# A change to a kernel

A Trainium2 kernel in Tile. Each change is traced through the code before it is run; then its result is given, and at the end why.

## The inputs

From the reference program:

~~~python
D_MODEL = 2048
BATCH = 1
SEQ = 256
DEPTH = 1
RET_HEADS = 4
RET_QK_DIM = 64
RET_V_DIM = 128
RET_WIDTH = RET_HEADS * RET_V_DIM
RET_CHUNK = 128
RET_COLS = 2 * RET_HEADS * RET_QK_DIM + 2 * RET_WIDTH
RWKV_HEADS = 8
RWKV_HEAD_DIM = 64
RWKV_WIDTH = RWKV_HEADS * RWKV_HEAD_DIM
RWKV_DECAY_RANK = 96
RWKV_A_RANK = 96
RWKV_GATE_RANK = 256
RWKV_GN_EPS = 64e-5
RWKV_COLS = 3 * RWKV_WIDTH + RWKV_DECAY_RANK + RWKV_A_RANK + RWKV_GATE_RANK
MOBA_HEADS = 8
MOBA_HEAD_DIM = 128
MOBA_WIDTH = MOBA_HEADS * MOBA_HEAD_DIM
MOBA_BLOCK = 256
MOBA_TOPK = 3
MOBA_Q_CHUNK = 32
MOBA_COLS = 3 * MOBA_WIDTH
NEG_INF = -1e30
MIX_WIDTH = RET_WIDTH + RWKV_WIDTH + MOBA_WIDTH
IN_COLS = RET_COLS + RWKV_COLS + MOBA_COLS
D_FF = 5632
CONV_WIDTH = 3
NORM_EPS = 1e-6
kernel_name = "hybrid_retention_rwkv7_moba_convffn_trunk"
_drawn_inputs = setup_inputs
def setup_inputs(seed: int = 0) -> dict:
    key = jax.random.key(seed)
    ks = jax.random.split(key, 24)
    D, L = D_MODEL, DEPTH
    f32 = jnp.float32
    def nrm(k, shape, scale):
        return jax.random.normal(k, shape, f32) * scale
    ratio = (jnp.arange(RWKV_WIDTH, dtype=f32) / (RWKV_WIDTH - 1)) ** 0.85
    return {
        "x": nrm(ks[0], (BATCH, SEQ, D), 1.0),
        "c": nrm(ks[1], (BATCH, D), 1.0),
        "w_in": nrm(ks[2], (L, D, IN_COLS), D ** -0.5),
        "w_out": nrm(ks[3], (L, MIX_WIDTH, D), MIX_WIDTH ** -0.5),
        "rwkv_mu": jax.random.uniform(ks[4], (L, RWKV_COLS), f32),
        "rwkv_w0": (-6.5 + 5.0 * ratio)[None, :] + nrm(ks[5], (L, RWKV_WIDTH), 0.1),
        "rwkv_w_up": nrm(ks[6], (L, RWKV_DECAY_RANK, RWKV_WIDTH), 0.1 * RWKV_DECAY_RANK ** -0.5),
        "rwkv_a0": nrm(ks[7], (L, RWKV_WIDTH), 0.1),
        "rwkv_a_up": nrm(ks[8], (L, RWKV_A_RANK, RWKV_WIDTH), RWKV_A_RANK ** -0.5),
        "rwkv_g_up": nrm(ks[9], (L, RWKV_GATE_RANK, RWKV_WIDTH), RWKV_GATE_RANK ** -0.5),
        "rwkv_k_k": 0.85 + nrm(ks[10], (L, RWKV_WIDTH), 0.05),
        "rwkv_k_a": 1.0 + nrm(ks[11], (L, RWKV_WIDTH), 0.05),
        "rwkv_r_k": -0.04 + nrm(ks[12], (L, RWKV_HEADS, RWKV_HEAD_DIM), 0.1),
        "rwkv_ln_w": 1.0 + nrm(ks[13], (L, RWKV_WIDTH), 0.05),
        "rwkv_ln_b": nrm(ks[14], (L, RWKV_WIDTH), 0.02),
        "w_ffn_up": nrm(ks[15], (L, D, 2 * D_FF), D ** -0.5),
        "ffn_conv_w": nrm(ks[16], (L, CONV_WIDTH, 2 * D_FF), CONV_WIDTH ** -0.5),
        "ffn_conv_b": nrm(ks[17], (L, 2 * D_FF), 0.02),
        "w_ffn_down": nrm(ks[18], (L, D_FF, D), D_FF ** -0.5),
        "w_ada": nrm(ks[19], (L, D, 6 * D), 0.5 * D ** -0.5),
        "b_ada": nrm(ks[20], (L, 6 * D), 0.02),
        "norm_mix": 1.0 + nrm(ks[21], (L, D), 0.05),
        "norm_ffn": 1.0 + nrm(ks[22], (L, D), 0.05),
        "norm_final": 1.0 + nrm(ks[23], (D,), 0.05),
    }
def setup_inputs(seed=0):
    import zlib
    import numpy as np
    out = dict(_drawn_inputs(seed))
    spreads = {}
    factors = {'rwkv_w_up': 64.0,
     'rwkv_a0': 8.0,
     'rwkv_k_k': 200.0,
     'rwkv_k_a': 8.0,
     'rwkv_ln_w': 64.0,
     'rwkv_ln_b': 200.0,
     'ffn_conv_b': 27.508,
     'norm_mix': 3.893,
     'norm_ffn': 10.114}
    for name, (base, spread) in spreads.items():
        noise = np.random.default_rng([zlib.crc32(name.encode()), seed]).standard_normal(out[name].shape)
        drawn = base * np.exp(spread * noise) if base else spread * noise
        out[name] = __import__('jax').numpy.asarray(drawn.astype(out[name].dtype))
    for name, factor in factors.items():
        out[name] = (out[name] * factor).astype(out[name].dtype)
    return out
~~~

## The kernel

This version passes the check below. Parts that the changes do not touch are left out, as marked.

~~~python
import math
import numpy as np
import concourse.bass as bass
import concourse.tile as tile
from concourse import mybir
F32 = mybir.dt.float32
F32R = mybir.dt.float32r
I32 = mybir.dt.int32
AF = mybir.ActivationFunctionType
OP = mybir.AluOpType
AX = mybir.AxisListType
T = 256
D = 2048
NF = 16
DFF = 5632
NP = DFF // 128
EPS = 1e-6
GN_EPS = 64e-5
S_TILES = [12, 13, 14, 15, 4, 5, 6, 7]
W_TILES = [0, 1, 2, 3, 8, 9, 10, 11]
R_TILES = list(range(16, 28))
M_TILES = list(range(28, 52))
VISITS = (28, 12, 14)
UP_BEGUN = (22, 8, 4)
def spread(*lists):
    keyed = [((i + 0.5) / len(a), n, x) for n, a in enumerate(lists) for i, x in enumerate(a)]
    return [x for _, _, x in sorted(keyed, key=lambda v: v[:2])]
def weight_order():
    order = {}
    def build(m, visits, nk):
        left = {}
        out = []
        for t, ks in visits:
            n = left.get(t, nk)
            left[t] = n - len(ks)
            part = (3 if left[t] == 0 else 0) if n == nk else (2 if left[t] == 0 else 1)
            out += [(t, k, k == ks[0], k == ks[-1], part) for k in ks]
        assert not any(left.values())
        order[m] = out
    out, done = [], {}
    def visit(t, upto):
        a = done.get(t, 0)
        done[t] = upto
        if upto > a:
            part = 3 if upto - a == NF else 0 if a == 0 else 2 if upto == NF else 1
            out.extend((t, k, k == a, k == upto - 1, part) for k in range(a, upto))
    for f in range(4):
        out += [(t, f, f == 0, False, 3) for t in S_TILES] + [(t, f, f == 0, f == 3, 0) for t in W_TILES]
    for t in W_TILES:
        done[t] = 4
    others = R_TILES + M_TILES
    n1, m2, m3 = VISITS
    phases = [[(t, 4) for t in spread(others[:12], others[12:n1])],
              spread([(t, 8) for t in others[n1:]], [(t, 8) for t in others[:m2]]),
              [(t, 12) for t in W_TILES + others[:m3]]]
    for g, visits in enumerate(phases):
        for i in range(4):
            f = 4 * g + 4 + i
            n = len(visits)
            for t, k in visits[n * i // 4:n * (i + 1) // 4]:
                visit(t, k)
            out += [(t, f, False, f == NF - 1, 3) for t in S_TILES]
    for t in W_TILES + others:
        visit(t, NF)
    order["in"] = out
    K = lambda a, b: list(range(4 * a, 4 * b))
    early, rest = K(0, 1) + K(2, 3), K(3, 4)
    build("out", [(t, early) for t in range(8)] + [(t, early + rest) for t in range(8, NF)]
          + [(t, rest + K(1, 2)) for t in range(8)] + [(t, K(1, 2)) for t in range(8, NF)], NF)
    pairs = []
    n = 0
    for b in UP_BEGUN:
        pairs.append(list(range(n, n + b)))
        n += b
    v = [(t, K(0, g + 1)) for g in range(3) for i in pairs[g] for t in (i, NP + i)]
    whole = list(range(n, NP))
    last = spread(*pairs) + whole
    for i in last:
        g = next((g for g in range(3) if i in pairs[g]), -1)
        v += [(t, K(g + 1, 4)) for t in (i, NP + i)]
    build("up", v, NF)
    build("down", [(t, last) for t in range(NF)], NP)
    return order, {i: n for n, i in enumerate(last)}
ORDER, RANK = weight_order()
VEC = {}
# ... lines 86 to 91 left out
NVEC = _n
CST = {}
_n = 0
for _name, _w in (("ident", 128), ("mean", 1), ("one", 1), ("sel", 2), ("d16", 2), ("par", 2), ("blk", 128),
                  ("mask", 256), ("ndist", 256)):
    CST[_name] = (_n, _w)
    _n += _w
NCST = _n
def constants():
    c = np.zeros((128, NCST), np.float64)
    p = np.arange(128)[:, None]
    i = np.arange(128)[None, :]
    def put(name, a):
        o, w = CST[name]
        c[:, o:o + w] = a
    put("ident", p == i)
    put("blk", p // 64 == i // 64)
    same = p // 32 == i // 32
    put("mask", np.concatenate([same & (p < i), same & (p <= i)], 1))
    own = np.where(p >= i, -(p - i), -1e30)
    put("ndist", np.concatenate([-(128 + p - i), own], 1))
    put("mean", 1.0 / D)
    put("one", 1.0)
    put("sel", p // 64 == np.arange(2)[None, :])
    put("d16", (p % 32) // 16 == np.arange(2)[None, :])
    put("par", p % 2 == np.arange(2)[None, :])
    dec = np.zeros((128, 4, 256))
    j = np.arange(128)[:, None]
    t = np.arange(256)[None, :]
    for h in range(4):
        lg = math.log1p(-(2.0 ** (-5 - h)))
        dec[:, h] = np.where(t >= j, np.exp(lg * np.maximum(t - j, 0)), 0.0) * 64 ** -0.5
    return c.astype(np.float32), dec.reshape(128, -1).astype(np.float32)
ADA = {"mix_shift": 0, "mix_gain": 16, "g1": 32, "ffn_shift": 48, "ffn_gain": 64, "g2": 80}
RAWB, EXTRA, CONVB, AHEAD = 3, 2, 3, 2
LATE_ADA = (16, 4, 4, 2, 0, 7, 9, 6)
EARLY = 6
WAITS = (8, 20, 24)
TASKS = 5
LEAD = ((112, 0), (145, 8), (152, 6), (164, 4), (172, 3), (186, 1))
def trunk(tc, A):
    nc = tc.nc
    V, S, PE, G = nc.vector, nc.scalar, nc.tensor, nc.gpsimd
    from contextlib import ExitStack
    ctx = ExitStack()
    def pool(name, bufs, **kw):
        return ctx.enter_context(tc.tile_pool(name=name, bufs=bufs, **kw))
    const = pool("const", 1)
    arena = pool("arena", 30)
    stream = pool("stream", 1)
    small = pool("small", 1)
    region = ctx.enter_context(ExitStack())
    extra = region.enter_context(tc.tile_pool(name="extra", bufs=EXTRA))
    mixer, tail = [], []
    def new_stage(pools, name, **kw):
        region.close()
        pools.append(region.enter_context(tc.tile_pool(name=name, reuse_waits="tile", **kw)))
    psum = pool("psum", 1, space=bass.MemoryType.PSUM)
    count = [0]
    def nm(s):
        count[0] += 1
        return f"{s}{count[0]}"
    def s4(name, dt=F32):
        return arena.tile([128, 4, T], dt, tag="s4", name=nm(name))
    def s2(name, dt=F32):
        return mixer[0].tile([128, 512], dt, tag="s2", name=nm(name), bufs=5)
    def s1(name, dt=F32):
        return mixer[0].tile([128, T], dt, tag="s1", name=nm(name), bufs=7)
    def tiny(name, w, dt=F32, bufs=4):
        return small.tile([128, w], dt, tag=f"t{w}", name=nm(name), bufs=bufs)
    alive = [0]
    def done(n=1):
        alive[0] -= n
    def bank(name="bg"):
        alive[0] += 1
        return psum.tile([128, 512], F32, tag="bg", name=nm(name), bufs=4)
    def flat(ap):
        return ap.rearrange("p a b -> p (a b)")
    def rsqrt(x, w):
        y = tiny("rsy", w)
        a = tiny("rsa", w)
        yi = y.bitcast(I32)
        V.tensor_scalar(yi, x.bitcast(I32), 1, None, op0=OP.logical_shift_right)
        V.tensor_scalar(yi, yi, -1.0, float(0x5F3759DF), op0=OP.mult, op1=OP.add)
        for _ in range(3):
            V.scalar_tensor_tensor(a, y, -0.5, y, op0=OP.mult, op1=OP.mult)
            V.tensor_tensor(a, a, x, op=OP.mult)
            V.scalar_tensor_tensor(y, a, 1.5, y, op0=OP.add, op1=OP.mult)
        return y
    cst = const.tile([128, NCST], F32, name="cst")
    vec = const.tile([128, NVEC], F32, name="vec")
    vsplit, csplit = VEC["cw0"][0], CST["blk"][0]
    S.dma_start(vec[:, 0:vsplit], A["vec"][:, 0:vsplit])
    S.dma_start(cst[:, 0:csplit], A["cst"][:, 0:csplit])
    def K(name, a=0, b=None):
        o, w = CST[name]
        return cst[:, o + a:o + (w if b is None else b)]
    def vv(name, i=0, n=1):
        o, _ = VEC[name]
        return vec[:, o + i:o + i + n]
    ident = K("ident")
    XT = [s4("x") for _ in range(4)]
    for g in range(4):
        nc.sync.dma_start(XT[g], A["xT"][:, 4 * g:4 * g + 4, :])
    def mix(a, b):
        out = []
        n = max(len(a), 1)
        j = 0
        for i, x in enumerate(a):
            out.append(x)
            want = (i + 1) * len(b) // n
            out += b[j:want]
            j = want
        return out + b[j:]
    def ada(kind, fs):
        return [("ada", p, f) for f in fs for p in ((kind,) if kind[0] == "g" else (kind + "_shift", kind + "_gain"))]
    blk = {m: [("w", m, b) for b in range(len(ORDER[m]) // 16)] for m in ORDER}
    win, out, up, down = (blk[m] for m in ("in", "out", "up", "down"))
    def begun(m, f):
        return next(n for n, o in enumerate(ORDER[m]) if o[1] >= f) // 16
    stream_items = []
    for f in range(4):
        stream_items += ada("mix", [f]) + win[f:f + 1]
    cut = [begun("in", f) for f in range(4, NF)]
    for f in range(4, NF):
        part = win[4 if f == 4 else cut[f - 5]:cut[f - 4]]
        stream_items += mix(part[:-1], ada("mix", [f])) + part[-1:]
    n_extra = len(stream_items)
    n_lead = len(stream_items) + len(win) - cut[-1] + 16
    late = ada("g1", range(NF)) + ada("ffn", range(NF))
    cut_up = [begun("up", 4 * g) for g in range(4)]
    parts = [(win[cut[-1]:], 0)] + [(out[n:n + 5], 0) for n in range(0, 20, 5)]
    parts += [(up[cut_up[g]:cut_up[g + 1]], 2) for g in range(3)]
    for n, (part, after) in zip(LATE_ADA, parts):
        n_part = len(part) - after
        stream_items += mix(part[:n_part], late[:n]) + part[n_part:]
        late = late[n:]
    cut = cut_up
    stream_items += mix(up[cut[3]:-2], ada("g2", range(4))) + up[-2:]
    stream_items += mix(down[:30], ada("g2", range(4, NF))) + down[30:]
    raws = []
    kinds = []
    chunks = []
    loaded = [0]
    consumed = [0]
    def lead():
        c = len(chunks)
        return next((n for end, n in LEAD if c < end), 0)
    def place(it):
        n = loaded[0]
        held = [kinds[i] for i in range(consumed[0], n)]
        if it[0] == "w" and n >= n_lead and held.count("arena") < lead():
            return "arena", [flat(s4("raw")) for _ in range(2)]
        if held.count("raw") + held.count("extra") < RAWB + EXTRA * (n < n_extra):
            if n < n_extra and n % 5 in (1, 3):
                return "extra", [extra.tile([128, 2048], F32, tag="raw", name=nm("raw"))]
            return "raw", [stream.tile([128, 2048], F32, tag="raw", name=nm("raw"), bufs=RAWB)]
        return None
    def pump():
        while loaded[0] < len(stream_items):
            it = stream_items[loaded[0]]
            got = place(it)
            if got is None:
                return
            kinds.append(got[0])
            raws.append(got[1])
            src = A["w_" + it[1]][it[2]] if it[0] == "w" else A["w_ada"][ADA[it[1]] + it[2]]
            w = 2048 // len(got[1])
            for i, r in enumerate(got[1]):
                nc.sync.dma_start(r, src[:, w * i:w * i + w])
            loaded[0] += 1
            if loaded[0] == 9:
                nc.sync.dma_start(cst[:, csplit:], A["cst"][:, csplit:])
                nc.sync.dma_start(vec[:, vsplit:], A["vec"][:, vsplit:])
    pump()
    silu_c = const.tile([128, 16], F32, name="silu_c")
    S.activation(silu_c, vv("c", 0, 16), AF.Silu)
    cb = const.tile([128, D], F32, name="cb")
    def ybank(name):
        return psum.tile([128, 512], F32, tag="y", name=nm(name), bufs=1)
    def mean_square(x):
        acc = None
        for g in range(4):
            sq = s4("sq")
            S.activation(sq, x[g], AF.Square)
            if acc is None:
                acc = sq
            else:
                V.tensor_tensor(acc, acc, sq, op=OP.add)
        V.tensor_tensor(acc[:, 0:2], acc[:, 0:2], acc[:, 2:4], op=OP.add)
        V.tensor_tensor(acc[:, 0], acc[:, 0], acc[:, 1], op=OP.add)
        ms = ybank("ms")
        for h in range(2):
            PE.matmul(ms[:, h:h + 1], acc[:, 0, 128 * h:128 * h + 128], K("mean"), start=(h == 0), stop=True,
                      skip_group_check=True)
        return ms
    def norm_bcast(ms, name):
        m = tiny("m", 2)
        V.tensor_scalar(m, ms[:, 0:2], EPS, None, op0=OP.add)
        r = rsqrt(m, 2)
        out = ybank(name)
        for h in range(2):
            PE.matmul(out[:, 128 * h:128 * h + 128], r[:, h:h + 1].to_broadcast([128, 128]), ident,
                      start=True, stop=True)
        return out
    XN = {"mix": XT}
    RS = {}
    def norm_scale(ms, kind):
        ps = norm_bcast(ms, "rs")
        RS[kind] = small.tile([128, T], F32, tag="rs", name="rs_" + kind)
        S.copy(RS[kind], ps[:, 0:T])
    ms = mean_square(XT)
    for g in range(4):
        ps = psum.tile([128, 512], F32, tag="bg", name=nm("cb"), bufs=4)
        for j in range(4):
            PE.matmul(ps[:, 128 * j:128 * j + 128], silu_c[:, 4 * g + j:4 * g + j + 1].to_broadcast([128, 128]), ident,
                      start=True, stop=True)
        S.copy(cb[:, 512 * g:512 * g + 512], ps)
    norm_scale(ms, "mix")
    mod = {n: const.tile([128, NF], F32, name=f"mod_{n}") for n in ADA}
    bias1 = const.tile([128, 96], F32, name="bias1")
    V.tensor_scalar(bias1, vv("b_ada", 0, 96), 1.0, None, op0=OP.add)
    H = {}
    known = {}
    def ada_block(p, f, raw):
        m = mod[p][:, f:f + 1]
        V.scalar_tensor_tensor(raw, raw, 1.0, cb, op0=OP.mult, op1=OP.mult, accum_out=m)
        if p[-4:] == "gain":
            V.scalar_tensor_tensor(m, m, bias1[:, ADA[p] + f:ADA[p] + f + 1], vv("norm_" + p[:3], f), op0=OP.add,
                                   op1=OP.mult)
            known[p[:3]] = f + 1
            if p[:3] in XN:
                h_tile(p[:3], f)
        else:
            V.tensor_tensor(m, m, vv("b_ada", ADA[p] + f), op=OP.add)
    def split(g, sl, src):
        if g not in MX:
            MX[g] = s4("mxhi", F32R), s4("mxlo", F32R)
        hi, lo = (flat(x)[:, sl] if isinstance(sl, slice) else x[:, :, sl[0]] for x in MX[g])
        S.copy(hi, src)
        V.tensor_tensor(lo, src, hi.bitcast(F32), op=OP.subtract)
    def h_tile(kind, f):
        g, j = f // 4, f % 4
        if g not in H:
            H[g] = s4("hhi", F32R), s4("hlo", F32R)
        hi, lo = H[g]
        gain, shift = (mod[kind + n][:, f:f + 1] for n in ("_gain", "_shift"))
        xn = small.tile([128, T], F32, tag="xn", name=nm("xn"), bufs=2)
        V.scalar_tensor_tensor(xn, XN[kind][g][:, j], gain, RS[kind], op0=OP.mult, op1=OP.mult)
        S.activation(hi[:, j], xn, AF.Identity, bias=shift)
        V.scalar_tensor_tensor(lo[:, j], xn, shift, hi[:, j].bitcast(F32), op0=OP.add, op1=OP.subtract)
    hooks = {}
    pos = [0]
    half_of = [0]
    def convert_until(c):
        while len(chunks) <= c and pos[0] < len(stream_items):
            it = stream_items[pos[0]]
            raw = raws[pos[0]]
            if it[0] == "ada":
                ada_block(it[1], it[2], raw[0])
            else:
                half = half_of[0]
                hi = stream.tile([128, 8, 128], F32R, tag="hi", name=nm("hi"), bufs=CONVB)
                lo = stream.tile([128, 8, 128], F32R, tag="lo", name=nm("lo"), bufs=CONVB)
                src = raw[half] if len(raw) == 2 else raw[0][:, 1024 * half:1024 * half + 1024]
                S.copy(flat(hi), src)
                V.tensor_tensor(flat(lo), src, flat(hi).bitcast(F32), op=OP.subtract)
                chunks.append((it[1], 16 * it[2] + 8 * half, hi, lo))
                half_of[0] = 1 - half
                if half_of[0]:
# ... lines 362 to 369 left out
    def group_tile(t):
        g = t // 4
        if g not in proj:
            proj[g] = s4(f"proj{g}_")
        return proj[g][:, t % 4]
    moba_tiles = {}
    def evac_in(t, part, ps):
        if t < 28:
            dst = group_tile(t)
            if ps.shape[-1] == 512:
                dst = proj[t // 4][:, t % 4:t % 4 + 2].rearrange("p a b -> p (a b)")
        else:
            if t // 4 not in moba_tiles:
                moba_tiles[t // 4] = s4("mb")
            dst = moba_tiles[t // 4][:, t % 4]
        if part in (0, 3):
            S.copy(dst, ps)
        else:
            V.tensor_tensor(dst, ps, dst, op=OP.add)
        if part == 2:
            if t == W_TILES[-1]:
                first_task[0] = (rwkv(), 0)
            if t == R_TILES[-1]:
                tasks.append((retention(), 0))
                hold.add(0)
            if t >= 28 and t % 3 == 0:
                tasks.append((moba((t - 28) // 3), 2))
    MX = {}
    finished = set()
    def retention():
# ... lines 400 to 405 left out
        ss = const.tile([128, 8], F32, name="ret_ss")
        O = s4("ret_o")
        Ov = O.rearrange("p a b -> p (a b)").rearrange("p (a b) -> p a b", a=8)
        yield 2
        for h in range(4):
            pb = slice(64 * (h % 2), 64 * (h % 2) + 64)
            q, k = q2k2[pb, h // 2], q2k2[pb, 2 + h // 2]
            sc = bank("ret_s")
            PE.matmul(sc[:, 0:256], k[:, 0:128], q, start=True, stop=True)
            PE.matmul(sc[:, 256:384], k[:, 128:256], q[:, 128:256], start=True, stop=True)
            vt = bank("ret_v")
            for j in range(2):
                PE.transpose(vt[:, 128 * j:128 * j + 128], vg[:, h, 128 * j:128 * j + 128], ident)
# ... lines 419 to 439 left out
        V.tensor_scalar(m, ss, EPS, None, op0=OP.add)
# ... lines 441 to 475 left out
        rs = tiny("rs", 2)
# ... lines 477 to 502 left out
    def rwkv():
        omu = const.tile([128, 16], F32, name="omu")
        V.tensor_scalar(omu, vv("mu", 0, 16), -1.0, 1.0, op0=OP.mult, op1=OP.add)
        oka = const.tile([128, 4], F32, name="oka")
        V.tensor_scalar(oka, vv("k_a", 0, 4), -1.0, 1.0, op0=OP.mult, op1=OP.add)
        wua = arena.tile([128, 2, 512], F32, tag="s4", name="wua")
        S.copy(wua[:, 0, 0:1], proj[3][:, 3, 0:1])
        G.dma_start(wua, A["wua"])
        gup = arena.tile([128, 2, 512], F32, tag="s4", name="gup")
        S.copy(gup[:, 0, 0:1], proj[3][:, 3, 0:1])
        G.dma_start(gup, A["g_up"])
        def shift(grp):
            x = proj[grp]
            m = s4("rwm")
            for j in range(4):
                t = 4 * grp + j
                S.activation(m[:, j], x[:, j], AF.Copy, scale=omu[:, t:t + 1])
                V.scalar_tensor_tensor(m[:, j, 1:], x[:, j, 0:T - 1], vv("mu", t), m[:, j, 1:],
                                       op0=OP.mult, op1=OP.add)
            return m
# ... lines 523 to 580 left out
        while 0 not in finished:
# ... lines 582 to 584 left out
        PC = const.tile([128, 4, 8], F32, name="pc")
        R = [arena.tile([128, 8, 128], F32, tag="s4", name=f"R{h}") for h in range(2)]
        vT, bT, kT = (arena.tile([128, 2, 512], F32, tag="s4", name=n) for n in ("vT", "bT", "kT"))
# ... lines 588 to 645 left out
        X = {}
        YV = arena.tile([128, 2, 512], F32, tag="s4", name="yv")
# ... lines 648 to 699 left out
        for n in (2, 4, 8):
            for m, b in enumerate(range(0, 16, 2 * n)):
                lo, up = slice(b, b + n), slice(b + n, b + 2 * n)
                tv = tmp[:, n ** 3 * m:n ** 3 * (m + 1)].rearrange("p (c j k) -> p c j k", c=n, j=n)
                pv = pr[:, n * n * m:n * n * (m + 1)].rearrange("p (c j) -> p c j", c=n)
                V.tensor_tensor(tv, adv[:, None, up, lo].to_broadcast([128, n, n, n]),
                                xv[:, lo, None, lo].to_broadcast([128, n, n, n]), op=OP.mult)
                V.tensor_reduce(pv, tv, axis=AX.X, op=OP.add)
            for m, b in enumerate(range(0, 16, 2 * n)):
                lo, up = slice(b, b + n), slice(b + n, b + 2 * n)
                tv = tmp[:, n ** 3 * m:n ** 3 * (m + 1)].rearrange("p (c i j) -> p c i j", c=n, i=n)
                pv = pr[:, n * n * m:n * n * (m + 1)].rearrange("p (c j) -> p c j", c=n)
                V.tensor_tensor(tv, xv[:, up, up].rearrange("p j i -> p i j")[:, None].to_broadcast([128, n, n, n]),
                                pv[:, :, None, :].to_broadcast([128, n, n, n]), op=OP.mult)
                V.tensor_reduce(xv[:, lo, up], tv, axis=AX.X, op=OP.add)
            yield
# ... lines 716 to 722 left out
        bd = [arena.tile([128, 8, 128], F32, tag="s4", name=f"bd{h}") for h in range(2)]
# ... lines 724 to 733 left out
        for h in range(2):
            for g in range(2):
                y = bank("y")
                for e in range(4):
                    hd = 4 * g + e
                    PE.matmul(y[:, 128 * e:128 * e + 128], bd[h][:, hd], R[h][:, hd], start=(e == 0), stop=True,
                              skip_group_check=True)
                yield
                y1 = s2("y1")
                S.activation(y1, y, AF.Copy, scale=K("d16", 0, 1))
                yield 1
                zp = bank("zp")
                for e in range(4):
                    PE.matmul(zp[:, 128 * e:128 * e + 128], X[h, g][:, e, 0:128], y1[:, 128 * e:128 * e + 128],
# ... lines 748 to 753 left out
                for e in range(4):
                    hd = 4 * g + e
                    PE.matmul(y[:, 128 * e:128 * e + 128], bd[h][:, hd], z1[:, 128 * e:128 * e + 128], start=False,
                              stop=True, skip_group_check=True)
                yield
                S.copy(R[h][:, 4 * g:4 * g + 4], y.rearrange("p (a b) -> p a b", a=4))
                done()
                yield 1
            mt = bank("mt")
            for f in range(4):
                m = s1("m1c")[:, 0:128]
# ... lines 765 to 770 left out
        U = arena.tile([128, 2, 512], F32, tag="s4", name="U")
        sb = mixer[0].tile([128, 4, 128], F32, name="sb")
        pcs = mixer[0].tile([128, 4, 128], F32, name="pcs")
        V.memset(sb, 0.0)
        mixed = s4("mix_rwkv")
        for h in range(2):
            y = psum.tile([128, 512], F32, tag="y", name=f"yps{h}", bufs=1)
            for hd in range(8):
                cs = slice(64 * hd, 64 * hd + 64)
                PE.matmul(y[:, cs], ident, YV[:, h, cs], start=(hd == 0), stop=False, skip_group_check=True)
            yield 2
            for q in range(4):
# ... lines 783 to 787 left out
                if c > 0:
                    ups = bank("u")
                    for f in range(4):
                        PE.matmul(ups[pb, 128 * f:128 * f + 128], M1[:, f, ts], sb[:, f], start=True, stop=True)
                    for f in range(4):
                        PE.matmul(y[pb, 128 * f:128 * f + 128], Rt[:, f, ts], sb[:, f], start=False, stop=False,
                                  skip_group_check=True)
                if c < 7:
                    sp = bank("sp")
                    for f in range(4):
                        fs = slice(128 * f, 128 * f + 128)
                        PE.matmul(sp[:, fs], kT[pb, h, fs], vT[pb, h, fs], start=(f == 0), stop=False,
                                  skip_group_check=True)
                if c > 0:
                    V.tensor_tensor(uu, ups[pb].rearrange("p (a b) -> p a b", a=8), u0, op=OP.add)
                    done()
                    if c < 7:
                        for f in range(4):
                            S.activation(pcs[:, f], sb[:, f], AF.Copy, scale=PC[:, f, c:c + 1])
                else:
                    V.tensor_copy(uu, u0)
                yield
                if c < 7:
                    for f in range(4):
                        fs = slice(128 * f, 128 * f + 128)
                        PE.matmul(sp[:, fs], bT[pb, h, fs], U[pb, h, fs], start=False, stop=True,
                                  skip_group_check=True)
                    spv = sp.rearrange("p (a b) -> p a b", a=4)
                    for e in range(2):
                        eb = slice(64 * e, 64 * e + 64)
                        es = slice(64 * e, 64 * e + 64)
                        if c > 0:
                            V.tensor_tensor(sb[eb, :, es], spv[eb, :, es], pcs[eb, :, es], op=OP.add)
                        else:
                            V.tensor_copy(sb[eb, :, es], spv[eb, :, es])
                    done()
                yield 2 * (q < 3)
            for hd in range(8):
                PE.matmul(y[:, 64 * hd:64 * hd + 64], X[h, hd // 4][:, hd % 4, 128:256],
                          U[:, h, 64 * hd:64 * hd + 64], start=False, stop=True, skip_group_check=True)
            yield
            y8 = y.rearrange("p (a b) -> p a b", a=8)
            mean = tiny("mean", 8)
            V.tensor_reduce(mean, y8, axis=AX.X, op=OP.add)
            V.tensor_scalar(mean, mean, -1.0 / 64, None, op0=OP.mult)
            yc = s2("yc")
            yc8 = yc.rearrange("p (a b) -> p a b", a=8)
            V.tensor_tensor(yc8, y8, mean[:, :, None].to_broadcast([128, 8, 64]), op=OP.add)
            sq = s2("sq")
            S.activation(sq, yc, AF.Square, scale=0.125)
            yield
            var = tiny("var", 8)
            V.tensor_reduce(var, sq.rearrange("p (a b) -> p a b", a=8), axis=AX.X, op=OP.add)
            V.tensor_scalar(var, var, GN_EPS, None, op0=OP.add)
            rstd = rsqrt(var, 8)
            V.tensor_tensor(yc8, yc8, rstd[:, :, None].to_broadcast([128, 8, 64]), op=OP.mult)
            yield 1
            yt = bank("yt")
            for f in range(4):
                PE.transpose(yt[:, 128 * f:128 * f + 128], yc[:, 128 * f:128 * f + 128], ident)
            yield
            sl = slice(128 * h, 128 * h + 128)
            for f in range(4):
                dst = mixed[:, f, sl]
                V.scalar_tensor_tensor(dst, yt[:, 128 * f:128 * f + 128], vv("ln_w", f), bv[:, f, sl],
                                       op0=OP.mult, op1=OP.add)
                V.scalar_tensor_tensor(dst, dst, vv("ln_b", f), gate[:, f, sl], op0=OP.add, op1=OP.mult)
            done()
            split(1, (sl,), mixed[:, :, sl])
            yield
        finished.add(1)
    x1 = []
    def step(t):
        try:
            need = next(t)
            return (t, need or 0)
        except StopIteration:
            return None
    def run_tasks(n):
        for i in range(n):
            head = first_task[0]
            if head and alive[0] + head[1] <= 3 and (i % 2 == 0 and not hold - finished or not tasks):
                first_task[0] = step(head[0])
                continue
            for i, (t, need) in enumerate(tasks):
                if alive[0] + need <= 3:
                    break
            else:
                if head and alive[0] + head[1] <= 3:
                    first_task[0] = step(head[0])
                continue
            tasks.pop(i)
            again = step(t)
            if again:
                tasks.append(again)
    def run_until(ready):
        while not ready():
            run_tasks(1)
    def out_start():
        for g in range(4):
            x = s4("x1")
            S.copy(x[:, 0, 0:1], mod["g1"][:, NF - 1:])
            G.dma_start(x, A["xT"][:, 4 * g:4 * g + 4, :])
            x1.append(x)
        for g in (0, 2):
            run_until(lambda: g in finished)
    def wait_for(g):
        run_until(lambda: g in finished)
    def evac_out(t, part, ps):
        dst = x1[t // 4][:, t % 4]
        V.scalar_tensor_tensor(dst, ps, mod["g1"][:, t:t + 1], dst, op0=OP.mult, op1=OP.add)
        if part == 2:
            if t:
                norm_sum()
            norm_acc(t, dst)
    norm = {}
    def norm_acc(t, x):
        sq = small.tile([128, T], F32, tag="xn", name=nm("nsq"), bufs=2)
        S.activation(sq, x, AF.Square)
        norm.setdefault("sq", []).append(sq)
    def norm_sum(last=False):
        while len(norm["sq"]) > (not last):
            t = norm["n"] = norm.get("n", -1) + 1
            if t == 0:
                norm["ps"] = psum.tile([128, 512], F32, tag="y", name=nm("nps"), bufs=1)
            sq = norm["sq"].pop(0)
            for h in range(2):
                PE.matmul(norm["ps"][:, h:h + 1], sq[:, 128 * h:128 * h + 128], K("mean"), start=(t + h == 0),
                          stop=(t == NF - 1), skip_group_check=True)
    XG = []
    c0 = const.tile([128, 2 * EARLY], F32, name="c0")
    def ffn_early():
        new_stage(tail, "tail", bufs=4)
        hi, lo = (tail[0].tile([128, 4, T + 2], F32R, tag="gt", name=n) for n in ("xghi", "xglo"))
        XG.extend((hi, lo))
        gain, shift = mod["ffn_gain"], mod["ffn_shift"]
        for f in range(4):
            S.activation(hi[:, f, 0:T], x1[0][:, f], AF.Copy, scale=gain[:, f:f + 1])
            V.scalar_tensor_tensor(lo[:, f, 0:T], x1[0][:, f], gain[:, f:f + 1], hi[:, f, 0:T].bitcast(F32),
                                   op0=OP.mult, op1=OP.subtract)
        sh = shift[:, 0:4, None].to_broadcast([128, 4, 2])
        S.copy(hi[:, :, T:], sh)
        V.tensor_tensor(lo[:, :, T:], sh, hi[:, :, T:].bitcast(F32), op=OP.subtract)
    def ffn_start():
        norm_sum(True)
        norm_scale(norm["ps"], "ffn")
        XN["ffn"] = x1
        H.clear()
        for f in range(known["ffn"]):
            hooks.setdefault(first_up + H_LAG + f // 2, []).append(lambda f=f: h_tile("ffn", f))
    def scale_early():
        for i in range(EARLY // 2):
            V.tensor_tensor(UP[i], UP[i], RS["ffn"][:, None, :].to_broadcast([128, 4, T]), op=OP.mult)
    GT = {}
    uv = {}
    UP = {}
    def evac_up(t, part, ps):
        i = t % NP
        if part == 0:
            if i // 2 not in UP:
                UP[i // 2] = s4("up")
            S.copy(UP[i // 2][:, 2 * (i % 2) + t // NP], ps[:, 0:T])
            if i < EARLY:
                S.copy(c0[:, 2 * i + t // NP:2 * i + t // NP + 1], ps[:, T:T + 1])
                if i == EARLY - 1 and t >= NP:
                    scale_early()
            return
        if part < 3:
            sb = UP[i // 2][:, 2 * (i % 2) + t // NP]
            if i < EARLY:
                j = 2 * i + t // NP
                V.scalar_tensor_tensor(sb, ps, c0[:, j:j + 1], sb, op0=OP.add, op1=OP.add)
            else:
                V.tensor_tensor(sb, ps, sb, op=OP.add)
            ps = sb
        u = tail[0].tile([128, T], F32, tag="u", name=nm("u"), bufs=5)
        S.activation(u, ps, AF.Identity, scale=vv("cw2", t), bias=vv("cb", t))
        V.scalar_tensor_tensor(u[:, 1:], ps[:, 0:T - 1], vv("cw1", t), u[:, 1:], op0=OP.mult, op1=OP.add)
        V.scalar_tensor_tensor(u[:, 2:], ps[:, 0:T - 2], vv("cw0", t), u[:, 2:], op0=OP.mult, op1=OP.add)
        if t < NP:
            uv[t] = u
            return
        S.activation(u, u, AF.Silu)
        v = uv.pop(i)
        V.tensor_tensor(v, v, u, op=OP.mult)
        g, j = RANK[i] // 4, RANK[i] % 4
        if g not in GT:
            first = lambda n: tail[0].tile([128, 4, T], F32R, tag="gt", name=nm(n))
            GT[g] = (first("ghi"), first("glo")) if g < 2 else (s4("ghi", F32R), s4("glo", F32R))
        hi, lo = GT[g]
        S.copy(hi[:, j], v)
        V.tensor_tensor(lo[:, j], v, hi[:, j].bitcast(F32), op=OP.subtract)
    def evac_down(t, part, ps):
        dst = x1[t // 4][:, t % 4]
        V.scalar_tensor_tensor(dst, ps, mod["g2"][:, t:t + 1], dst, op0=OP.mult, op1=OP.add)
        if t == 0:
            norm["acc"] = small.tile([128, T], F32, tag="rs", name="final_sq")
            S.activation(norm["acc"], dst, AF.Square)
        else:
            sq = small.tile([128, T], F32, tag="xn", name=nm("nsq"), bufs=2)
            S.activation(sq, dst, AF.Square)
            V.tensor_tensor(norm["acc"], norm["acc"], sq, op=OP.add)
        S.activation(dst, dst, AF.Copy, scale=vv("norm_final", t))
    def finish():
        ps = bank("ms")
        for h in range(2):
            PE.matmul(ps[:, h:h + 1], norm["acc"][:, 128 * h:128 * h + 128], K("mean"), start=(h == 0), stop=True,
                      skip_group_check=True)
        rs = norm_bcast(ps, "rs3")
        for g in range(4):
            V.tensor_tensor(x1[g], x1[g], rs[:, None, 0:T].to_broadcast([128, 4, T]), op=OP.mult)
            nc.sync.dma_start(A["outT"][:, 4 * g:4 * g + 4, :], x1[g])
    def operands(m, k):
        src = H if m in ("in", "up") else MX if m == "out" else GT
        if m == "down":
            k = RANK[k]
        hi, lo = src[k // 4]
        return hi[:, k % 4], lo[:, k % 4]
    evac = {"in": evac_in, "out": evac_out, "up": evac_up, "down": evac_down}
    n_chunks = sum(len(w) for w in ORDER.values()) // 8
    H_LAG = 2
    first_mix = next(n for n, o in enumerate(ORDER["in"]) if o[4] == 2) // 8 + 1
    first_out = len(ORDER["in"]) // 8
    first_up = first_out + len(ORDER["out"]) // 8
    first_down = first_up + len(ORDER["up"]) // 8
    hooks.setdefault(first_mix, []).append(lambda: new_stage(mixer, "mixer", bufs=1))
    hooks.setdefault(first_out, []).append(out_start)
    hooks.setdefault(first_out + WAITS[0], []).append(lambda: wait_for(3))
    hooks.setdefault(first_out + WAITS[1], []).append(lambda: wait_for(1))
    hooks.setdefault(first_out + WAITS[2], []).append(ffn_early)
    hooks.setdefault(first_up, []).append(ffn_start)
    opened, both, pair, turn = {}, {}, [None], [0]
    for c in range(n_chunks):
        convert_until(c + AHEAD)
        for f in hooks.pop(c, []):
            f()
        m, base, whi, wlo = chunks[c]
        ready = []
        for j in range(8):
            t, k, first, last, part = ORDER[m][base + j]
            if first:
                spare = c >= first_up
                turn[0] += 1
                if m == "in" and k == 0 and t in S_TILES + W_TILES:
                    if t % 2 == 0:
                        tag, n = ("bg", 4) if t in S_TILES else ("mm", 3) if t != W_TILES[-2] else ("y", 1)
                        pair[0] = psum.tile([128, 512], F32, tag=tag, name=nm("pair"), bufs=n)
                    both[t] = pair[0]
                    opened[t] = pair[0][:, T * (t % 2):T * (t % 2) + T]
                elif spare and turn[0] % 2:
                    opened[t] = psum.tile([128, 512], F32, tag="bg", name=nm("mm"), bufs=4)
                else:
                    opened[t] = psum.tile([128, 512], F32, tag="mm", name=nm("mm"), bufs=3)
            early = m == "up" and t % NP < EARLY and k < 4
            ps = opened[t][:, 0:T + 2] if early else opened[t][:, 0:T]
            hi, lo = (x[:, k] for x in XG) if early else operands(m, k)
            two = t in both
            PE.matmul(ps, whi[:, j], hi, start=first and not (two and t % 2), stop=False, skip_group_check=two)
            PE.matmul(ps, whi[:, j], lo, start=False, stop=False, skip_group_check=two)
            PE.matmul(ps, wlo[:, j], hi, start=False, stop=last, skip_group_check=two)
            if last:
                del opened[t]
                if not two:
                    ready.append((t, part, ps))
                elif t % 2:
                    ready.append((t - 1, part, both.pop(t)))
                    del both[t - 1]
        for t, part, ps in ready:
            evac[m](t, part, ps)
        run_tasks(TASKS)
    finish()
    ctx.close()
_INS = ["vec", "cst", "dec", "xT", "w_ada", "w_in", "w_out", "w_up", "w_down", "wua", "g_up"]
def layouts(inputs):
    f = {k: np.asarray(v) for k, v in inputs.items()}
    fm = lambda a: np.ascontiguousarray(a.reshape(-1, 128).T)
    a = {}
    a["xT"] = np.ascontiguousarray(f["x"][0].T.reshape(NF, 128, T).transpose(1, 0, 2))
    mu = np.zeros((16, 128), np.float32)
    m0 = f["rwkv_mu"][0]
# ... lines 1068 to 1089 left out
    def cut(w, order, kt):
        n = w.shape[1] // 128
        t = w.reshape(kt, 128, n, 128)
        ks = np.array([o[1] for o in order])
        ts = np.array([o[0] for o in order])
        blocks = t[ks, :, ts, :].reshape(-1, 16, 128, 128)
        return np.ascontiguousarray(blocks.transpose(0, 2, 1, 3)).reshape(-1, 128, 2048)
# ... lines 1097 to 1104 left out
    p[:, 3584:] = q
    a["w_in"] = cut(p, ORDER["in"], NF)
    a["w_out"] = cut(f["w_out"][0], ORDER["out"], NF)
    a["w_up"] = cut(f["w_ffn_up"][0], ORDER["up"], NF)
    a["w_down"] = cut(f["w_ffn_down"][0], ORDER["down"], NP)
    return a
def kernel(**inputs):
    import concourse.bacc as bacc
    from concourse.bass_utils import run_bass_kernel_spmd
    nc = bacc.Bacc("TRN2", target_bir_lowering=False, num_devices=1)
    arrays = layouts(inputs)
    A = {n: nc.dram_tensor(n, arrays[n].shape, F32, kind="ExternalInput").ap() for n in _INS}
    A["outT"] = nc.dram_tensor("outT", (128, NF, T), F32, kind="ExternalOutput").ap()
    with tile.TileContext(nc) as tc:
        trunk(tc, A)
    r = run_bass_kernel_spmd(nc, [arrays], core_ids=[0])
    o = np.asarray(r.results[0]["outT"])
    return np.ascontiguousarray(o.transpose(2, 1, 0)).reshape(1, T, D)
~~~

## The check

Each version is built for the chip and then run in the instruction-level simulator with its race detector on. The run must end, and the outputs must be finite and agree with the reference within bounds. A version can fail by a data race, a semaphore race, a deadlock, NaN or inf, wrong values, a read of memory that it has not written, or a refusal by the build. The simulator fills memory that was never written with NaN and refuses most reads of bytes that still belong to an earlier tile. Tile gives a tile its slot at its first write; tiles of one tag take their slots in the order in which the code first writes them, while other ready work may be reordered; a deadlock over slots is found when the kernel is built.

## Change 1, to the kernel above

~~~diff
--- before.py
+++ after.py
@@ -215,7 +215,7 @@
     cut = [begun("in", f) for f in range(4, NF)]
     for f in range(4, NF):
         part = win[4 if f == 4 else cut[f - 5]:cut[f - 4]]
-        stream_items += mix(part[:-1], ada("mix", [f])) + part[-1:]
+        stream_items += part + ada("mix", [f]) if f == 4 else mix(part[:-1], ada("mix", [f])) + part[-1:]
     n_extra = len(stream_items)
     n_lead = len(stream_items) + len(win) - cut[-1] + 16
     late = ada("g1", range(NF)) + ada("ffn", range(NF))
@@ -897,23 +897,21 @@
         dst = x1[t // 4][:, t % 4]
         V.scalar_tensor_tensor(dst, ps, mod["g1"][:, t:t + 1], dst, op0=OP.mult, op1=OP.add)
         if part == 2:
-            if t:
-                norm_sum()
             norm_acc(t, dst)
     norm = {}
     def norm_acc(t, x):
-        sq = small.tile([128, T], F32, tag="xn", name=nm("nsq"), bufs=2)
-        S.activation(sq, x, AF.Square)
-        norm.setdefault("sq", []).append(sq)
-    def norm_sum(last=False):
-        while len(norm["sq"]) > (not last):
-            t = norm["n"] = norm.get("n", -1) + 1
-            if t == 0:
-                norm["ps"] = psum.tile([128, 512], F32, tag="y", name=nm("nps"), bufs=1)
-            sq = norm["sq"].pop(0)
-            for h in range(2):
-                PE.matmul(norm["ps"][:, h:h + 1], sq[:, 128 * h:128 * h + 128], K("mean"), start=(t + h == 0),
-                          stop=(t == NF - 1), skip_group_check=True)
+        if t == 0:
+            norm["acc"] = small.tile([128, T], F32, tag="rs", name=nm("acc"))
+            S.activation(norm["acc"], x, AF.Square)
+        else:
+            sq = small.tile([128, T], F32, tag="xn", name=nm("nsq"), bufs=2)
+            S.activation(sq, x, AF.Square)
+            G.tensor_tensor(norm["acc"], norm["acc"], sq, op=OP.add)
+    def norm_mean(ps):
+        for h in range(2):
+            PE.matmul(ps[:, h:h + 1], norm["acc"][:, 128 * h:128 * h + 128], K("mean"), start=(h == 0), stop=True,
+                      skip_group_check=True)
+        return ps
     XG = []
     c0 = const.tile([128, 2 * EARLY], F32, name="c0")
     def ffn_early():
@@ -929,8 +927,7 @@
         S.copy(hi[:, :, T:], sh)
         V.tensor_tensor(lo[:, :, T:], sh, hi[:, :, T:].bitcast(F32), op=OP.subtract)
     def ffn_start():
-        norm_sum(True)
-        norm_scale(norm["ps"], "ffn")
+        norm_scale(norm_mean(ybank("nps")), "ffn")
         XN["ffn"] = x1
         H.clear()
         for f in range(known["ffn"]):
@@ -980,23 +977,15 @@
     def evac_down(t, part, ps):
         dst = x1[t // 4][:, t % 4]
         V.scalar_tensor_tensor(dst, ps, mod["g2"][:, t:t + 1], dst, op0=OP.mult, op1=OP.add)
-        if t == 0:
-            norm["acc"] = small.tile([128, T], F32, tag="rs", name="final_sq")
-            S.activation(norm["acc"], dst, AF.Square)
-        else:
-            sq = small.tile([128, T], F32, tag="xn", name=nm("nsq"), bufs=2)
-            S.activation(sq, dst, AF.Square)
-            V.tensor_tensor(norm["acc"], norm["acc"], sq, op=OP.add)
+        norm_acc(t, dst)
         S.activation(dst, dst, AF.Copy, scale=vv("norm_final", t))
     def finish():
-        ps = bank("ms")
-        for h in range(2):
-            PE.matmul(ps[:, h:h + 1], norm["acc"][:, 128 * h:128 * h + 128], K("mean"), start=(h == 0), stop=True,
-                      skip_group_check=True)
+        rs = norm_bcast(norm_mean(bank("ms")), "rs3")
         rs = norm_bcast(ps, "rs3")
-        for g in range(4):
-            V.tensor_tensor(x1[g], x1[g], rs[:, None, 0:T].to_broadcast([128, 4, T]), op=OP.mult)
-            nc.sync.dma_start(A["outT"][:, 4 * g:4 * g + 4, :], x1[g])
+        for a, b in ((0, 1), (1, 4), (4, 8), (8, 12), (12, 16)):
+            x = x1[a // 4][:, a % 4:(b - 1) % 4 + 1]
+            V.tensor_tensor(x, x, rs[:, None, 0:T].to_broadcast([128, b - a, T]), op=OP.mult)
+            nc.sync.dma_start(A["outT"][:, a:b, :], x)
     def operands(m, k):
         src = H if m in ("in", "up") else MX if m == "out" else GT
         if m == "down":
~~~

### Trace

1. The diff, in order.
   - `stream_items`: for f == 4 the ada items follow the whole `part`. Touches stream order and the raw slots.
   - `evac_out`/`norm_acc`/`norm_sum`: the running PSUM sum on tag "y" becomes an SBUF accumulator on tag "rs", with squares on tag "xn" and adds on `G`. `norm_mean(ps)` is new.
   - `ffn_start`: `norm_scale(norm_mean(ybank("nps")), "ffn")`.
   - `evac_down`: calls `norm_acc(t, dst)`.
   - `finish`: one added `rs = ...` line, a kept `rs = norm_bcast(ps, "rs3")`, removal of `ps = bank("ms")`, and output in five pieces instead of four.

2. Stream order. Precedence gives `(part + ada) if f == 4 else mix(...)`. The first 64 entries of "in" (four f, 16 tiles each) fill blocks 0..3. Phase 0 has 28 visits; the first quarter is 7 visits of 4 k, so 28 entries, and the first entry with k >= 4 is 64 + 28 = 92. `begun("in", 4)` = 92 // 16 = 5, so `part = win[4:5]`, one block with entries 64..79, all k < 4. Formerly `mix([], ada)` put both ada items first; now block 4 comes first.
   Does anything read `H[1]` before `h_tile("mix", 4)` is traced? Block 5 still follows the ada items in the stream, and entry 92 is in chunk 11. `convert_until` must pass the ada items before it can append chunks 10 and 11, as far as its printed lines show. The item count is unchanged, so `n_extra`, `n_lead` and the `n % 5` choice are unchanged. Closed.

3. The accumulator in "out". `small` has bufs=1, so tag "rs" has one slot, held by `rs_mix`. Its last reader is `h_tile("mix", 15)`, from an ada item that precedes the final "in" blocks. At t = 0, part 2, `S.activation(norm["acc"], x, AF.Square)` takes the slot. Is t = 0 the first with part 2? The visits run t = 0..7 on `early`, t = 8..15 on `early + rest`, then t = 0..7 again, which sets part 2 starting at t = 0. Yes.
   For t = 1, t = 8 and t = 15, `sq` rotates over two "xn" slots, is written by ScalarE and read by `G.tensor_tensor`. All three operands are fp32 SBUF [128, 256]; no PSUM operand, so GpSimd is legal. In the consecutive Pool adds each core reads back only its own partitions, so the cross-core hazard the Trainium skill's GPSIMD reference describes does not arise; semaphores come from Tile.

4. `ffn_start`. `ybank("nps")` takes the one "y" bank. `norm_mean` writes column 0 with start=True and column 1 with start=False. The bit of column 1 is cleared by the first, so it overwrites, as the PSUM page of the Trainium skill states for a bank and quadrant. `norm_bcast` reads `ms[:, 0:2]` into `m` before the second "y" tile is first written, so the single bank can pass on. `RS["ffn"]` then wants the "rs" slot; the last reader of `acc` is the pair of matmuls, issued earlier. No cycle.

5. `evac_down`. At t = 0 the "rs" slot is taken from `rs_ffn`, whose readers (`h_tile("ffn", f)`, `scale_early`) are all in the "up" stage. The first down evacuation comes after. The following `S.activation(dst, dst, AF.Copy, ...)` overwrites `dst` after the Square on the same engine, with tracked dependencies. Holds.

6. Output pieces. (0,1): `x1[0][:, 0:1]`. (1,4): `x1[0][:, 1:4]`, since 3 % 4 + 1 = 4. (4,8): `x1[1][:, 0:4]`. (12,16): `x1[3][:, 0:4]`. Shapes 1, 3, 4, 4, 4 match `b - a` and the DRAM slices, and cover 0..16 once.

7. Which `ps` does `rs = norm_bcast(ps, "rs3")` read? The new `finish` assigns no `ps`, so the name is free and resolves to the local of `trunk`. `trunk` does assign it: in the "cb" loop, then `ps = opened[t][:, 0:T + 2] if early else opened[t][:, 0:T]`, then `for t, part, ps in ready:`. So there is no NameError. "down" has 16 × 44 = 704 entries, 88 chunks; the last chunk is eight k of t = 15, and its `ready` holds (15, 3, ps). The name therefore means the raw down product of feature tile 15.

8. Is that bank still that tile's? Its tag is "mm" or "bg". After it, "mm" gets no new tile. "bg" gets only `bank("ms")`, which takes a free slot, and this tile's slot is held until its last accessor, the read here. Columns 0:2 were written by the matmuls. The read is of live bytes and ordered. The first "rs3" bank is written and never read; the second takes the "y" slot after it. The "t2" tag rotates over four slots with earlier readers already traced. No deadlock.

9. Values. The first call's `rs`, from the true mean square, is discarded. The second computes `m = ps[:, 0:2] + EPS`: down products of features 1920..2047 at tokens 0 and 1, 256 signed numbers. With `norm_ffn` scaled by 10.114 and a gated product of two conv outputs, their size is well above 1, and about half are negative.
   Take x = -1.0 in `rsqrt`: bits 0xBF800000, logical shift gives 0x5FC00000, and 0x5F3759DF minus that is about -0x88A621, bit pattern near 0xFF7759DF, that is y about -3.3e38. For x = -100 the pattern is near 0xFDD359DF, about -3.5e37. The first Newton line forms y * -0.5 * y, beyond fp32, so -inf; times x gives +inf; (inf + 1.5) * y = -inf.
   Only negatives with magnitude under about 0.23 avoid this.

10. Spread. `PE.matmul(out, r[:, h:h + 1].to_broadcast([128, 128]), ident, ...)` sums r[p] * ident[p, n] over p. An infinite r[p] meets zeros off the diagonal, and inf * 0 is NaN, so the columns of `rs` become NaN. All five multiplies write NaN to `x1` and so to `outT`.

11. Weighing. The stream move, the GpSimd accumulator and the split output close. The stale `ps` in `finish` is met on every schedule: were every value positive and finite, the result would still be wrong, but negative entries among 256 signed products are all but certain, so infinity then NaN is expected first. The forecast is non-finite values in the final normalisation.

Verdict before the run: it produces NaN or inf (chance of passing: 2 in 100).

### Result

The version produced NaN or inf.

~~~text
NonfiniteError: rsy2000_15107 has 3 nan elements, 1.171875%
~~~

## Trying a fix

Step 7 found this: `finish` reads a stale `ps`. In `rsy2000_15107`, 3 of 256 elements are 1.171875%, fitting `norm_bcast`'s [128, 2] tile. Step 9's arithmetic gives NaN seeds directly for inputs between about -0.93 and -0.23.

~~~diff
--- before.py
+++ after.py
@@ -982,5 +982,4 @@
     def finish():
         rs = norm_bcast(norm_mean(bank("ms")), "rs3")
-        rs = norm_bcast(ps, "rs3")
         for a, b in ((0, 1), (1, 4), (4, 8), (8, 12), (12, 16)):
             x = x1[a // 4][:, a % 4:(b - 1) % 4 + 1]
~~~

The remaining call passes the mean square from `norm_mean(bank("ms"))`, which is positive, so the seed and Newton steps stay finite. One fewer bank and pair of small tiles are taken, so no slot wait is added. The five output pieces have not yet been compared with the reference, and a wrong value there could have been hidden; their slices cover tiles 0 to 15 once with matching shapes, so this weighs little. Chance of passing: 94 in 100.

The patched version passed the check.

The pass confirms that the leftover call was the fault: deleting it cures it and keeps the rest of the change. No ordering is added and no overlap given up. The five output pieces now agree with the reference within bounds. The patched version was not run on a chip. The forecast's "pair of small tiles" is false: a `norm_bcast` call takes three, `m`, `rsy` and `rsa`.

## Why change 1 failed

The deciding rule is Python name scope: a name that a nested function neither assigns nor takes as a parameter resolves to the enclosing function's variable of that name, if there is one, with whatever it last held. Before the change, the local `ps = bank("ms")` protected the call. The code settles that a chip would be harmed: the output would be scaled by a function of the wrong data, whether or not anything checks for NaN.

The trace in hindsight. Steps 7 and 9 decide it: step 7 finds what `ps` means, and step 9 feeds signed values to `rsqrt`. Its patterns for -1 and -100 recount correctly. Step 9 is false in "Only negatives with magnitude under about 0.23 avoid this": from about 0.233 to 0.932 the seed is NaN at once, with no infinity before it. Step 11 is false in "infinity then NaN is expected first": values past about -0.932 go to -inf and stay there inside `rsqrt`, so the reported NaN likely comes from the band; no input values are printed. The inf * 0 of step 10 is a later consequence that the message does not show. Step 2 leans partly on left-out lines of `convert_until`. The patched version keeps the `f == 4` ordering, the SBUF accumulator and the five output pieces, so its pass clears them in the simulator together, though not each alone.

To carry over. When a change removes a local assignment inside a nested function but a later line still reads that name, find which enclosing variable it now resolves to and what that variable last held, and check whether the line overwrites a correct result.
